# A change to a kernel

A Trainium2 kernel in Tile for eight cores. Each change is traced through the code before it is run; then its result is given, and at the end why.

## The inputs

From the reference program:

~~~python
D_MODEL = 1024
BATCH = 1
SEQ = 1024
DEPTH = 1
N_ATTN_HEADS = 8
HEAD_DIM = 64
ATTN_WIDTH = N_ATTN_HEADS * HEAD_DIM
N_CONV_GROUPS = 8
CONV_GROUP_DIM = 64
CONV_WIDTH = N_CONV_GROUPS * CONV_GROUP_DIM
CONV_KSIZE = 3
D_FF = 2816
Q_BLOCK = 128
N_SUBLAYERS = 3
N_MOD = 3
EPS = 1e-6
FFN_RES_WEIGHT = 0.5
MIX_IN_WIDTH = 3 * CONV_WIDTH + 3 * ATTN_WIDTH + 2 * D_MODEL
kernel_name = "hybrid_shortconv_stickbreaking_macaron_block"
_drawn_inputs = setup_float32
def setup_float32(seed: int = 0) -> dict:
    key = jax.random.key(0)
    ks = jax.random.split(key, 24)
    f32 = jnp.float32
    L, D = DEPTH, D_MODEL
    def nrm(k, shape, s):
        return jax.random.normal(k, shape, f32) * s
    return {
        "x": nrm(ks[0], (BATCH, SEQ, D), 1.0),
        "c": nrm(ks[1], (BATCH, D), 1.0),
        "w_ada": nrm(ks[2], (L, D, N_SUBLAYERS * N_MOD * D), 0.5 * D ** -0.5),
        "b_ada": nrm(ks[3], (L, N_SUBLAYERS * N_MOD * D), 0.02),
        "norm1_g": 1.0 + nrm(ks[4], (L, D), 0.02),
        "ffn1_w_gu": nrm(ks[5], (L, D, 2 * D_FF), D ** -0.5),
        "ffn1_w_down": nrm(ks[6], (L, D_FF, D), D_FF ** -0.5),
        "norm2_g": 1.0 + nrm(ks[7], (L, D), 0.02),
        "w_mix_in": nrm(ks[8], (L, D, MIX_IN_WIDTH), D ** -0.5),
        "b_merge": nrm(ks[9], (L, 2, D), 0.02),
        "conv_w": nrm(ks[10], (L, CONV_KSIZE, CONV_WIDTH), CONV_KSIZE ** -0.5),
        "w_conv_out": nrm(ks[11], (L, CONV_WIDTH, D), CONV_WIDTH ** -0.5),
        "w_attn_out": nrm(ks[12], (L, ATTN_WIDTH, D), ATTN_WIDTH ** -0.5),
        "w_out": nrm(ks[13], (L, D, D), D ** -0.5),
        "norm3_g": 1.0 + nrm(ks[14], (L, D), 0.02),
        "ffn2_w_gu": nrm(ks[15], (L, D, 2 * D_FF), D ** -0.5),
        "ffn2_w_down": nrm(ks[16], (L, D_FF, D), D_FF ** -0.5),
        "final_g": 1.0 + nrm(ks[17], (D,), 0.02),
    }
def setup_float32(seed=0):
    import zlib
    import numpy as np
    out = dict(_drawn_inputs(seed))
    spreads = {}
    factors = {'norm1_g': 8.0,
     'norm2_g': 7.217,
     'b_merge': 8.0,
     'norm3_g': 64.0,
     'final_g': 8.093,
     'w_attn_out': 3.04}
    for name, (base, spread) in spreads.items():
        noise = np.random.default_rng([zlib.crc32(name.encode()), seed]).standard_normal(out[name].shape)
        drawn = base * np.exp(spread * noise) if base else spread * noise
        out[name] = __import__('jax').numpy.asarray(drawn.astype(out[name].dtype))
    for name, factor in factors.items():
        out[name] = (out[name] * factor).astype(out[name].dtype)
    return out
def setup_inputs():
    return {k: jnp.asarray(v).astype(jnp.bfloat16) for k, v in setup_float32(0).items()}
~~~

## The kernel

This version passes the check below. Parts that the changes do not touch are left out, as marked.

~~~python
import contextlib
import itertools
import concourse.bass as bass
import concourse.tile as tile
from concourse import mybir
BF = mybir.dt.bfloat16
F32 = mybir.dt.float32
ALU = mybir.AluOpType
AF = mybir.ActivationFunctionType
AX = mybir.AxisListType
GROUPS = [list(range(8))]
ALL = ("core_a", "core_b", "hbm")
P = 128
H = 64
EPS = 1e-6
HS = 2816 // 8
HT = ((0, 128), (128, 128), (256, 96))
# ... lines 18 to 26 left out
def kernel(tc, ins, outs):
# ... lines 28 to 32 left out
    def load(out, in_, depth=0, eng=None, after=None):
        i = (eng or nc.sync).dma_start(out=out, in_=in_)
        prev = [after] if after is not None else []
        if depth:
            if len(paced) >= depth:
                prev.append(paced[-depth])
            paced.append(i)
# ... lines 40 to 44 left out
    with (
        tc.sbuf_pool(name="wp", bufs=1) as wp,
        tc.sbuf_pool(name="ap", bufs=1) as ap,
        tc.sbuf_pool(name="sp", bufs=3) as sp,
        tc.psum_pool(name="pb", bufs=4) as pb,
        tc.psum_pool(name="pa", bufs=2) as pa,
        tc.manual_schedule(engines={mybir.EngineType.PE, mybir.EngineType.Activation, mybir.EngineType.DVE,
                                    mybir.EngineType.SP}),
    ):
# ... lines 54 to 56 left out
        def exchange(name, dst, sems, hold=None):
            if hold is not None:
                tc.hold_ready_signals(GROUPS, sent_by[hold].ins, stream=name)
            with tc.collective(replica_groups=GROUPS, shared_outs=[d[:] for d in dst], sems=sems, stream=name) as cc:
                with tc.issue_after(sent_by[order[-1]].ins) if order else contextlib.nullcontext():
                    yield cc
            sent_by[name] = cc.last_trigger
            order.append(name)
        def b1(name, shape=None, dt=F32):
            return pb.tile(shape or [P, 512], dt, name=name, tag="b1")
        def b2(name):
            return pa.tile([P, 1024], F32, name=name, tag="b2")
# ... lines 69 to 73 left out
        wada = wp.tile([P, 9216], BF, name="wada", tag="Wg")
# ... lines 75 to 77 left out
        for i, nm in enumerate(("norm1_g", "norm2_g", "norm3_g")):
# ... lines 79 to 83 left out
        def load_gu(nm, tag, depth=0):
            w = wp.tile([P, 8, 2, HS], BF, name=nm + "_s", tag=tag)
            src = ins[nm][0, :, :].rearrange("(k p) (g n) -> p k g n", p=P, g=2)
            for k in range(8):
                load(w[:, k, :, :], src[:, k, :, bass.ds(pid * HS, HS)], depth)
            return w
        def load_dn(nm, tag, depth=0):
            w = wp.tile([P, 3, 1024], BF, name=nm + "_s", tag=tag)
# ... lines 92 to 96 left out
        D = 3
        wgu1 = load_gu("ffn1_w_gu", "wgu1")
        wd1 = load_dn("ffn1_w_down", "wd1", D)
        for i in range(2048, 9216, 1024):
            load(wada[:, i:i + 1024], ins["w_ada"][0, :, i:i + 1024], D)
        ident = ap.tile([P, P], BF, name="ident")
        nc.gpsimd.memset(ident[:], 0.0)
        nc.gpsimd.affine_select(out=ident[:], in_=ident[:], pattern=[[-1, P]], compare_op=ALU.not_equal,
# ... lines 105 to 109 left out
        ones = ap.tile([P, P], BF, name="ones")
        nc.vector.memset(ones[:], 1.0)
# ... lines 112 to 120 left out
        nc.vector.tensor_copy(hmask[:], hsel[:, bass.ds(pidv % 2, 1)])
# ... lines 122 to 130 left out
        def warm(n, bank=b1):
            ps = bank("warm")
            for i in range(n):
                nc.tensor.matmul(ps[:, 0:512].rearrange("p (a b) -> p a b", a=4), lhsT=zer[:],
# ... lines 135 to 137 left out
        def ada_mm(lo, hi, tag):
            ps = b1("psada" + tag)
            for j in range(lo, hi):
                nc.tensor.matmul(ps[:, 2 * (j - lo):2 * (j - lo) + 2], lhsT=wada[:, j * P:(j + 1) * P], rhs=chl[:],
                                 start=True, stop=True)
            return lo, hi, tag, ps
        def ada_send(lo, hi, tag, ps, hold=None):
            n = hi - lo
            mine = ap.tile([P, n], F32, name="mine" + tag)
            mr = nc.vector.tensor_reduce(mine[:], ps[:, 0:2 * n].rearrange("p (n t) -> p n t", t=2), AX.X, ALU.add)
            every = ap.tile([P, 8, n], F32, name="every" + tag)
            with exchange("ada" + tag, [every], 1, hold) as cc:
                recv = cc.sems[0]
                inc = cc.remote_dma_broadcast_einops(every[:], mine[:], remote_sem=recv, repeat="R p f -> S p R f")
                cc.wait_inc(recv, inc, acquire=[every[:]])
            return lo, hi, every, mr
        def ada_sum(lo, hi, every, sent):
            red = ap.tile([P, hi - lo], F32, name="red%d" % lo)
            nc.vector.tensor_reduce(red[:], every[:].rearrange("p r f -> p f r"), AX.X, ALU.add)
            nc.vector.tensor_tensor(mod[:, lo:hi], red[:], vecT[:, lo:hi], ALU.add)
        def gscale(i):
            gs = ap.tile([P, 8], F32, name="gs%d" % i)
            nc.vector.scalar_tensor_tensor(gs[:], in0=mod[:, 24 * i + 8:24 * i + 16], scalar=1.0,
                                           in1=vecT[:, 72 + 8 * i:80 + 8 * i], op0=ALU.add, op1=ALU.mult)
            return gs
        def gate_half(i):
            gh = ap.tile([P, 8], F32, name="gh%d" % i)
            nc.vector.tensor_scalar(gh[:], mod[:, 24 * i + 16:24 * i + 24], 0.5, None, ALU.mult)
            return gh
        nc.scalar.activation(scr[:], epst[:], AF.Silu)
        junk = sp.tile([P, 1024], BF, name="junk", tag="w2", bufs=2)
        ssq = ap.tile([P, 2], F32, name="ssq")
        nc.scalar.activation(junk[:, 512:1024], xr[:, 512:1024], AF.Square, accum_out=ssq[:, 1:2])
        nc.vector.tensor_tensor_reduce(junk[:, 0:512], xr[:, 0:512], xr[:, 0:512], 1.0, 0.0, ALU.mult, ALU.add, ssq[:, 0:1])
        ms = ap.tile([P, 1], F32, name="ms")
        nc.vector.tensor_tensor(ms[:], ssq[:, 0:1], ssq[:, 1:2], ALU.add)
        nc.vector.tensor_scalar(ms[:], ms[:], 1.0 / 1024, EPS, ALU.mult, ALU.add)
# ... lines 175 to 183 left out
        psv = b1("psv", [P, P], BF)
        nc.tensor.transpose(psv[:, 0:124], vec[0:124, :], ident[0:124, 0:124])
        xn = ap.tile([P, 1024], BF, name="xn", tag="t1")
        nc.vector.tensor_scalar(xn[:], xr[:], inv1[:, 0:1], None, ALU.mult)
# ... lines 188 to 191 left out
        for c in range(2):
            pst = b1("pst", [P, 512], BF)
            for d in range(4):
                nc.tensor.transpose(pst[:, d * P:(d + 1) * P], xn[:, (4 * c + d) * P:(4 * c + d + 1) * P], ident[:])
            (nc.vector.tensor_copy, nc.scalar.copy)[c](xnf[:, c * 512:(c + 1) * 512], pst[:])
        xT = ap.tile([P, 8, P], BF, name="xT")
        pst2 = b1("pst2", [P, 1024], BF)
        for d in range(8):
            nc.tensor.transpose(pst2[:, d * P:(d + 1) * P], xr[:, d * P:(d + 1) * P], ident[:])
        nc.scalar.copy(xT[:].rearrange("p a b -> p (a b)"), pst2[:])
        psf = b1("psf", [P, 8], BF)
        nc.tensor.transpose(psf[:], fgr[:], ident[0:8, 0:8])
# ... lines 204 to 208 left out
        def gather(src, dst, n, chunks, name, hold=None):
            m = 8 // chunks
            with exchange(name, [dst[:, n, :, :, :]], chunks, hold) as cc:
                incs = []
                for i in range(chunks):
                    s = slice(i * m, (i + 1) * m)
                    incs.append(cc.remote_dma_broadcast_einops(
                        dst[:, n, s, :, :], src[:, s, n * H:(n + 1) * H], remote_sem=cc.sems[i],
                        repeat="R p k f -> S p k R f"))
                for i in range(chunks):
                    cc.wait_inc(cc.sems[i], incs[i], acquire=[dst[:, n, i * m:(i + 1) * m, :, :]])
        xna = ap.tile([P, 2, 8, 8, H], BF, name="xna", tag="A2")
        gather(xnT, xna, 0, 4, "xg0")
        scp = ap.tile([P, 1], F32, name="scp")
        with tc.issue_after(sent_by["xg0"].ins):
            nc.gpsimd.tensor_copy(scp[:], hsel[:, bass.ds(pidg % 2, 1)])
        def mod1(n, k):
            v = xna[:, n, k, :, :].rearrange("p r f -> p (r f)")
            nc.vector.tensor_scalar(v, v, gs1[:, k:k + 1], mod[:, k:k + 1], ALU.mult, ALU.add)
        def table(func, after):
            nc.scalar.activation(scr[0:after.shape[0], :], after, func, scale=0.0, bias=epst[0:after.shape[0], :])
        def rows(n):
            return slice(n * H, (n + 1) * H)
        def cols(v, m, f):
            return v.unsqueeze(2).broadcast_to([P, m, f])
        def gate_up(u, wgu, hT, n, t, hooks={}, split=1, bias=None):
            h0, hn = HT[t]
            pg, pu = b1("pg"), b1("pu")
            for g, ps in ((0, pg), (1, pu)):
                for k in range(8):
                    nc.tensor.matmul(ps[0:hn, :], lhsT=wgu[:, k, g, h0:h0 + hn],
                                     rhs=u[:, n, k, :, :].rearrange("p r f -> p (r f)"), start=k == 0, stop=k == 7)
                    if (g, k) in hooks:
                        hooks[g, k]()
            silu_mul(hT, n, t, pg, pu, bias, split)
        def silu_mul(hT, n, t, pg, pu, bias=None, split=1, inv=None):
            hn = HT[t][1]
            sg = sp.tile([P, 1024], F32, name="sg", tag="spf", bufs=2)
            f = H // split
            if inv is not None:
                nc.vector.tensor_tensor(sg[0:hn, 0:512], pg[0:hn, :], inv[0:hn, :], ALU.mult)
                nc.vector.tensor_tensor(sg[0:hn, 512:1024], pu[0:hn, :], inv[0:hn, :], ALU.mult)
                pg, pu = sg[:, 0:512], sg[:, 512:1024]
            for q in range(split):
                def part(v):
                    return v.rearrange("p (r f) -> p r f", f=H)[:, :, q * f:(q + 1) * f]
                o, g, u, s = part(hT[0:hn, t, n, :]), part(pg[0:hn, :]), part(pu[0:hn, :]), part(sg[0:hn, 0:512])
                if bias is None:
                    nc.scalar.activation(s, g, AF.Silu)
                    nc.vector.tensor_tensor(o, u, s, ALU.mult)
                else:
                    nc.scalar.activation(s, g, AF.Silu, bias=bias[0:hn, 2 * t:2 * t + 1])
                    nc.vector.scalar_tensor_tensor(o, in0=u, scalar=bias[0:hn, 2 * t + 1:2 * t + 2], in1=s,
                                                   op0=ALU.add, op1=ALU.mult)
        def gate_up_first(u, wgu, hT, ready=None, hook=None, bias=None, inv=None):
            ps = [[b1("pg"), b1("pu")] for t in range(2)]
            for k in range(8):
                if ready is not None:
                    ready(k)
                for t in range(2):
                    for g in range(2):
                        nc.tensor.matmul(ps[t][g][:], lhsT=wgu[:, k, g, t * P:(t + 1) * P],
                                         rhs=u[:, 0, k, :, :].rearrange("p r f -> p (r f)"), start=k == 0, stop=k == 7)
                if hook is not None:
                    hook(k)
            for t in range(2):
                silu_mul(hT, 0, t, *ps[t], bias=bias, inv=inv)
            pgu = b2("pgu")
            for g in range(2):
                for k in range(8):
# ... lines 279 to 321 stand in the diff
            add(*last)
        def residual_pe(n, recv, h, hprev, gh, sq, d0):
            ys = b1("ys", [P, 2, H])
            for d in range(2):
                for i in range(8):
                    nc.tensor.matmul(ys[:, d, :], lhsT=ident[:], rhs=recv[:, n, d0 + d, i, :], start=i == 0, stop=i == 7)
            def rest():
                for d in range(2):
                    nc.vector.scalar_tensor_tensor(h[:, d0 + d, rows(n)], in0=ys[:, d, :], scalar=gh[:, d0 + d:d0 + d + 1],
                                                   in1=hprev[:, d0 + d, rows(n)], op0=ALU.mult, op1=ALU.add)
                nc.scalar.activation(sq[:, d0:d0 + 2, :], h[:, d0:d0 + 2, rows(n)], AF.Square)
            return rest
        def new_sq():
            return sp.tile([P, 8, H], BF, name="sq", tag="sq", bufs=2)
        def scaled(h, gs, rs):
            f = rs.stop - rs.start
            t = sp.tile([P, 8, f], F32, name="hn", tag="w2", bufs=2)
            nc.vector.tensor_tensor(t[:], h[:, :, rs], cols(gs[:], 8, f), ALU.mult)
            return t
        def inverse_rms(sq, inv, rs, after=None):
            f = rs.stop - rs.start
            pss = b2("pss")
            for d in range(8):
                nc.tensor.matmul(pss[:, 0:f], lhsT=ones[:], rhs=sq[:, d, :], start=d == 0, stop=d == 7)
            rt = sp.tile([P, H], F32, name="rt", tag="rt", bufs=2)
            nc.scalar.activation(rt[:, 0:f], pss[:, 0:f], AF.Sqrt, scale=1.0 / 1024, bias=epst[:])
            if after is not None:
                table(after, rt[:, 0:1])
            nc.vector.reciprocal(inv[:, rs], rt[:, 0:f])
        def modulated(n, t, inv, i, u, m=4):
            for c in range(0, 8, m):
                uc = u[:, c:c + m, rows(n)]
                w = uc
                if i is not None:
                    w = sp.tile([P, m, H], F32, name="mw", tag="ccs", bufs=2)[:]
                nc.vector.tensor_tensor(w, t[:, c:c + m, :], inv[:, rows(n)].unsqueeze(1).broadcast_to([P, m, H]), ALU.mult)
                if i is not None:
                    nc.vector.tensor_tensor(uc, w, cols(mod[:, 24 * i + c:24 * i + c + m], m, H), ALU.add)
        h1 = ap.tile([P, 8, P], F32, name="h1", tag="hA")
        u2 = ap.tile([P, 8, P], BF, name="u2", tag="umod")
        inv2 = ap.tile([P, P], F32, name="inv2")
        hT1 = ap.tile([P, 3, 2, 512], BF, name="hT1", tag="hT")
        recv1 = ap.tile([P, 2, 8, 8, H], BF, name="recv1", tag="A4")
        gate_up_first(xna, wgu1, hT1, ready=lambda k: mod1(0, k))
# ... lines 366 to 372 stand in the diff
        shl = ap.tile([P, 8, 2], BF, name="shl")
        nc.vector.tensor_copy(shl[:, :, 0], mod[:, 48:56])
        nc.vector.tensor_tensor(shl[:, :, 1], mod[:, 48:56], shl[:, :, 0], ALU.subtract)
        for k in range(8):
# ... lines 377 to 392 stand in the diff
            load(wcv[:, k, :], wmi[:, k, 0:1536], 2, after=sent if k == 1 else None)
        wqk = wp.tile([P, 8, 1024], BF, name="wqk", tag="Wqkv_a")
        for k in range(8):
            load(wqk[:, k, :], wmi[:, k, 1536:2560], D)
        wv = wp.tile([P, 8, 512], BF, name="wv", tag="Wqkv_b")
        for k in range(0, 8, 2):
            load(wv[:, k:k + 2, :], wmi[:, k:k + 2, 2560:3072], D, after=copies[7] if k == 4 else None)
        wgt = wp.tile([P, 8, 2048], BF, name="wgt", tag="Wg")
        for g in range(2):
            for k in range(8):
                load(wgt[:, k, g * 1024:(g + 1) * 1024], wmi[:, k, 3072 + g * 1024:4096 + g * 1024], D,
                     )
        def column(ps, w, c0, c, n):
            for k in range(8):
                nc.tensor.matmul(ps[:, c, :], lhsT=w[:, k, c0 + c * P:c0 + (c + 1) * P],
                                 rhs=u2[:, k, rows(n)], start=k == 0, stop=k == 7)
        vc = ap.tile([P, 4, P + 2], F32, name="vc")
        cbs = ap.tile([P, 4, P], F32, name="cbs")
        def conv_steps(n):
            pcc = b1("pcc", [P, 8, H])
            for c in range(8):
                column(pcc, wcv, 512, c, n)
            ccs = sp.tile([P, 4, H], F32, name="ccs", tag="ccs", bufs=2)
            nc.scalar.copy(ccs[:], pcc[:, 0:4, :])
            yield lambda: nc.vector.tensor_tensor(vc[:, :, 2 + n * H:2 + (n + 1) * H], pcc[:, 4:8, :], ccs[:], ALU.mult)
            pcb = b1("pcb", [P, 4, H])
            for c in range(4):
                column(pcb, wcv, 0, c, n)
                if c == 3:
                    nc.scalar.copy(cbs[:, :, rows(n)], pcb[:])
                yield
        th = ap.tile([P, 16, P], F32, name="th")
        def gate_steps(n):
            for g in range(2):
                pgt = b1("pgt", [P, 8, H])
                for c in range(8):
                    column(pgt, wgt, g * 1024, c, n)
                    if c == 7:
                        yield lambda g=g, pgt=pgt: nc.vector.tensor_tensor(
                            th[:, 8 * g:8 * g + 8, rows(n)], pgt[:], cols(vecT[:, 96 + 8 * g:104 + 8 * g], 8, H), ALU.add)
                    else:
                        yield
        def gate_tanh(gs, n):
            t = th[:, gs, rows(n)]
            nc.scalar.activation(t, t, AF.Tanh, scale=0.5)
        qks = ap.tile([P, 2, 4, 2, P], BF, name="qks", tag="hB")
        def qk_in(n):
            ps = [b1("pqk", [P, 4, H]) for g in range(2)]
            for g in (1, 0):
                for c in range(4):
                    column(ps[g], wqk, 512 * g, c, n)
                    yield
            nc.scalar.copy(qks[:, 1, :, :, rows(n)], ps[1][:].unsqueeze(2).broadcast_to([P, 4, 2, H]))
            nc.vector.tensor_copy(qks[:, 0, :, :, rows(n)], ps[0][:].unsqueeze(2).broadcast_to([P, 4, 2, H]))
        def step(g, n):
            for _ in range(n):
                next(g, None)
# ... lines 450 to 456 stand in the diff
        rest = residual_pe(1, recv1, h1, xT, gh1, sq, 6)
        step(conv0, 3)
        rest()
        hs = scaled(h1, gs2, rows(1))
        qk0 = qk_in(0)
        step(qk0, 2)
        inverse_rms(sq, inv2, rows(1), AF.Softplus)
        step(qk0, 6)
        modulated(1, hs, inv2, 1, u2)
        vc0()
        step(qk0, 1)
        for _ in qk_in(1):
            pass
        pv = b1("pv")
        for k in range(8):
            nc.tensor.matmul(pv[:], lhsT=u2[:, k, :], rhs=wv[:, k, :], start=k == 0, stop=k == 7)
        vs = ap.tile([P, 8, 64], BF, name="vs")
        vsc = nc.vector.tensor_copy(vs[:].rearrange("p a b -> p (a b)"), pv[:])
        qt = ap.tile([P, 8, P], BF, name="qt", tag="t0")
        kt = ap.tile([P, 8, P], BF, name="kt", tag="t1")
        vh = ap.tile([P, 8, 64], BF, name="vh")
        with exchange("qkv", [qt, kt, vh], 3, "d10") as cc:
            incs = []
            for i, (dst, src) in enumerate(((kt, qks[:, 1, :, :, :]), (qt, qks[:, 0, :, :, :]), (vh, vs[:]))):
                s = src.rearrange("p c t f -> p (c t) f") if i < 2 else src
                incs.append(cc.remote_dma_broadcast_einops(dst[:], s, remote_sem=cc.sems[i], rearrange="R p S f -> S p R f"))
            for i, dst in enumerate((kt, qt, vh)):
                cc.wait_inc(cc.sems[i], incs[i], acquire=[dst[:]])
# ... lines 485 to 490 left out
        wout = [wp.tile([P, 4, 1024], BF, name="wout0", tag="wgu1"), wp.tile([P, 4, 1024], BF, name="wout1", tag="wd1")]
# ... lines 492 to 494 left out
        wgu2 = load_gu("ffn2_w_gu", "Wqkv_a", 5)
        wd2 = load_dn("ffn2_w_down", "Wqkv_b", 4)
        qf = qt[:].rearrange("p r f -> p (r f)")
        kz = ap.tile([P, 1024], BF, name="kz", tag="t2")
        nc.vector.tensor_scalar(kz[:], kt[:].rearrange("p r f -> p (r f)"), hmask[:, 0:1], None, ALU.mult)
# ... lines 500 to 505 left out
        with exchange("halo", [halo[:, 1:9, :]], 1, "d11") as cc:
            i0 = cc.remote_dma_broadcast_einops(halo[:, 1:9, :], hal[:].rearrange("p a b -> p (a b)"),
                                                remote_sem=cc.sems[0], repeat="R p f -> S p R f")
            cc.wait_inc(cc.sems[0], i0, acquire=[halo[:, 1:9, :]])
# ... lines 510 to 519 left out
        att = wp.tile([P, 4608 + 4 * 1024], BF, name="att", tag="Wconv")
# ... lines 521 to 528 left out
        def gates(n):
            for _ in range(n):
                evac = next(fill, None)
                if evac is not None:
                    late.append(evac)
# ... lines 534 to 536 left out
        ct = [sp.tile([P, 4, P], F32, name="ct", tag="w2", bufs=2) for i in range(2)]
        yc = ap.tile([P, 4, P], BF, name="yc")
        def tap(i):
            w = vecT[:, 112 + 4 * i:116 + 4 * i].unsqueeze(2).broadcast_to([P, 4, P])
            return nc.gpsimd.tensor_tensor(ct[min(i, 1)][:], vc[:, :, i:P + i], w, ALU.mult)
        def first():
            nc.gpsimd.tensor_copy(vc[:, :, 0:2], halo[:, bass.ds(pidg, 1), :].rearrange("p o (a b) -> p (o a) b", a=4))
            return tap(0)
        def acc():
            return nc.gpsimd.tensor_tensor(ct[0][:], ct[0][:], ct[1][:], ALU.add)
        conv_ops = [first, lambda: tap(1), acc, lambda: tap(2), acc]
        conv_done = []
        def pool_after(cast):
            with tc.issue_after(cast.ins):
                conv_done.append(conv_ops.pop(0)())
        for j in range(7, -1, -1):
            lo = j * P
            ps = b2("pz")
            for a, b in segs(lo):
                diag = a == lo
                nc.tensor.matmul(ps[:, a:b], lhsT=kz[:, lo:lo + P], rhs=qf[:, a:b], start=True, stop=not diag)
                if diag:
                    nc.tensor.matmul(ps[:, a:b], lhsT=ident[:], rhs=maskn[:], start=False, stop=True)
            spf = sp.tile([P, 1024], F32, name="spf", tag="spf", bufs=2)
            nc.scalar.activation(spf[:, lo:1024], ps[:, lo:1024], AF.Softplus, scale=0.125)
            nc.vector.scalar_tensor_tensor(dt(j, lo, 1024), in0=ps[:, lo:1024], scalar=0.125, in1=spf[:, lo:1024],
                                           op0=ALU.mult, op1=ALU.subtract)
            evacuate()
            with tc.issue_after(conv_done[-1].ins) if conv_done else contextlib.nullcontext():
                cast = nc.gpsimd.tensor_copy(spt(j, lo, 1024), spf[:, lo:1024])
            if j > 0:
                nc.vector.tensor_copy(sall(j - 1, lo, lo + P), spt(j, lo, lo + P))
                if j < 7:
# ... lines 570 to 576 stand in the diff
            nc.tensor.matmul(po[n][:], lhsT=zer[:], rhs=qf[:, n * 512:(n + 1) * 512], start=True, stop=False)
        walk = (5, 4, 3, 2, 1, 0, 6, 7)
        def exponent(i):
            j = walk[i]
            lo = j * P
            ps = b2("pe")
            for a, b in segs(lo):
                if a > lo:
                    nc.tensor.matmul(ps[:, a:b], lhsT=neg1[:], rhs=sall(j, a, b), start=True, stop=False)
                nc.tensor.matmul(ps[:, a:b], lhsT=tri[:], rhs=spt(j, a, b), start=a == lo, stop=True)
            at = att[:, 4608 + (i % 4) * 1024:5632 + (i % 4) * 1024]
            arg = sp.tile([P, 1024], F32, name="arg", tag="spf", bufs=2)
            nc.vector.tensor_tensor(arg[:, lo:1024], ps[:, lo:1024], dt(j, lo, 1024), ALU.add)
            nc.scalar.activation(at[:, lo:1024], arg[:, lo:1024], AF.Exp)
            return at
        def weighted(i, at):
            j = walk[i]
            for a, b in banks(j * P):
                n = a // 512
                nc.tensor.matmul(po[n][:, a - n * 512:b - n * 512], lhsT=vv[:, j, :, :].rearrange("p a b -> p (a b)"),
                                 rhs=at[:, a:b], start=False, stop=j == (0, 7)[n])
        gate_tanh(slice(0, 16), 0)
        ats = [exponent(0)]
        gates(5)
        ats.append(exponent(1))
        evacuate()
        for i in range(2, 8):
# ... lines 604 to 610 stand in the diff
        with tc.issue_after(conv_done[-1].ins):
            nc.gpsimd.tensor_tensor(yc[:], cbs[:], ct[0][:], ALU.mult)
        def outproj(w, y, n, d0, name):
            ps = b1(name, [P, 4, H])
            for d in range(4):
                for k in range(4):
                    nc.tensor.matmul(ps[:, d, :], lhsT=w[:, k, (d0 + d) * P:(d0 + d + 1) * P], rhs=y[:, k, rows(n)],
                                     start=k == 0, stop=k == 3)
            return ps
        def gated(g, d0, ps, n):
            t = th[:, 8 * g + d0:8 * g + d0 + 4, rows(n)]
            nc.vector.scalar_tensor_tensor(t, in0=t, scalar=1.0, in1=ps[:], op0=ALU.add, op1=ALU.mult)
        def conv_out(n):
            for d0 in (0, 4):
                gated(0, d0, outproj(wco, yc, n, d0, "pya"), n)
        os_ = ap.tile([P, 8, P], BF, name="os_", tag="t2")
        of = os_[:].rearrange("p a b -> p (a b)")
        nc.scalar.copy(of[:, 0:512], po[0][:])
        weighted(7, ats[7])
        nc.vector.tensor_copy(of[:, 512:1024], po[1][:])
        gate_tanh(slice(8, 16), 1)
        og = ap.tile([P, 8, P], BF, name="og", tag="t0")
        with exchange("og", [og], 1) as cc:
            i0 = cc.remote_dma_broadcast_einops(og[:], os_[:], remote_sem=cc.sems[0], rearrange="R p S f -> S p R f")
            cc.wait_inc(cc.sems[0], i0, acquire=[og[:]])
        og2 = ap.tile([P, 4, P], BF, name="og2")
        ogv = og[:].rearrange("p (a t) f -> p a t f", t=2)
        conv_out(0)
        nc.vector.tensor_copy(og2[0:64, :, :], ogv[0:64, :, 0, :])
        nc.vector.tensor_copy(og2[64:128, :, :], ogv[64:128, :, 1, :])
        conv_out(1)
        bias3 = ap.tile([P, 6], F32, name="bias3")
        def shift_bias(ts):
            ps = pa.tile([P, 4, 2], F32, name="psb", tag="b2")
            hn = HT[ts[-1]][1]
            for i, t in enumerate(ts):
                for g in range(2):
                    for k in range(8):
                        nc.tensor.matmul(ps[0:hn, 2 * i + g, :], lhsT=wgu2[:, k, g, t * P:t * P + hn], rhs=shl[:, k, :],
# ... lines 650 to 656 stand in the diff
        u3a = wp.tile([P, 2, 8, 8, H], BF, name="u3a", tag="Wconv")
        mg = ap.tile([P, 8, P], BF, name="mg", tag="t1")
        def merged(n, d0):
            gated(1, d0, outproj(wao, og2, n, d0, "pyb"), n)
            (nc.vector, nc.gpsimd)[n].tensor_tensor(mg[:, d0:d0 + 4, rows(n)], th[:, d0:d0 + 4, rows(n)], th[:, 8 + d0:12 + d0, rows(n)], ALU.add)
        hs1 = sp.tile([P, 8, H], F32, name="hn", tag="w2", bufs=2)
        inva = ap.tile([P, 8, H], F32, name="inva", tag="t2")
        sqs = [new_sq() for n in range(2)]
        def mixed(n, d0):
            pw = b1("pw", [P, 4, H])
            for d in range(d0, d0 + 4):
                for k in range(8):
                    nc.tensor.matmul(pw[:, d - d0, :], lhsT=wout[k // 4][:, k % 4, d * P:(d + 1) * P],
                                     rhs=mg[:, k, rows(n)], start=k == 0, stop=k == 7)
            hd = h2[:, d0:d0 + 4, rows(n)]
            def rest():
                w = sp.tile([P, 4, H], F32, name="rw", tag="ccs", bufs=2)
                nc.vector.tensor_tensor(w[:], pw[:], cols(gh2[:, d0:d0 + 4], 4, H), ALU.mult)
                nc.vector.tensor_tensor(hd, w[:], h1[:, d0:d0 + 4, rows(n)], ALU.add)
                nc.scalar.activation(sqs[n][:, d0:d0 + 4, :], hd, AF.Square)
            def scale():
                o = u3[:, d0:d0 + 4, rows(0)] if n == 0 else hs1[:, d0:d0 + 4, :]
                nc.vector.tensor_tensor(o, hd, cols(gs3[:, d0:d0 + 4], 4, H), ALU.mult)
            return rest, scale
        for n in range(2):
            for d0 in (0, 4):
                merged(n, d0)
        table(AF.Sqrt, mg[:, 0, 0:1])
        ms = [mixed(0, 0), mixed(0, 4)]
        for f in ms:
            f[0]()
            f[1]()
        gather(u3, u3a, 0, 4, "ug0", "og")
        ms = [mixed(1, 0), mixed(1, 4)]
        for f in ms:
            f[0]()
        inverse_rms(sqs[0], inv3, rows(0))
        with exchange("inv", [inva], 1, "og") as cc:
            i0 = cc.remote_dma_broadcast_einops(inva[:], inv3[:, rows(0)], remote_sem=cc.sems[0], repeat="R p f -> S p R f")
# ... lines 696 to 716 stand in the diff
                table(after, rt[0:f, 0:1])
            nc.vector.reciprocal(rt[0:f, 1:2], rt[0:f, 0:1])
            def send():
                orow = sp.tile([H, 1024], BF, name="orow", tag="w2", bufs=2)
                for c in range(2):
                    pt = b1("pt", [P, 512], BF)
                    for d in range(4):
                        nc.tensor.transpose(pt[0:f, d * P:(d + 1) * P], oT[:, 4 * c + d, rs], ident[:])
                    if c == 0:
                        nc.vector.tensor_scalar(orow[0:f, 0:512], pt[0:f, :], rt[0:f, 1:2], None, ALU.mult)
                    else:
                        nc.scalar.activation(orow[0:f, 512:1024], pt[0:f, :], AF.Copy, scale=rt[0:f, 1:2])
                with exchange("out%d" % i, [oall[i]], 1, "d21a" if i else "ug1") as cc:
                    i0 = cc.remote_dma_broadcast_einops(oall[i][:], orow[0:f, :], remote_sem=cc.sems[0], repeat="R p f -> S p R f")
# ... lines 731 to 807 stand in the diff
~~~

## The check

Each version is built for the chip and then run in the instruction-level simulator with its race detector on. The run must end, and the outputs must be finite and agree with the reference within bounds. A version can fail by a data race, a semaphore race, a deadlock, NaN or inf, wrong values, a read of memory that it has not written, or a refusal by the build. The simulator fills memory that was never written with NaN and refuses most reads of bytes that still belong to an earlier tile. Tile gives a tile its slot at its first write; tiles of one tag take their slots in the order in which the code first writes them, while other ready work may be reordered; a deadlock over slots is found when the kernel is built.

## Change 1, to the kernel above

~~~diff
--- before.py
+++ after.py
@@ -279,43 +279,43 @@
                     nc.tensor.matmul(pgu[0:96, g * 512:(g + 1) * 512], lhsT=wgu[:, k, g, 256:352],
                                      rhs=u[:, 0, k, :, :].rearrange("p r f -> p (r f)"), start=k == 0, stop=k == 7)
             silu_mul(hT, 0, 2, pgu[:, 0:512], pgu[:, 512:1024], bias=bias, inv=inv)
-        def down(hT, wd, recv, n, name, hold, hooks={}):
+        def down(hT, wd, rv, n, name, hold, hooks={}, f=H):
             copies = []
-            with exchange(name, [recv[:, n, :, :, :]], 48 if name == "d10" else 8, hold) as cc:
+            with exchange(name, [rv], 48 if name == "d10" else 8, hold) as cc:
                 incs = []
                 pds = {}
                 def mm(d, ts):
                     if d not in pds:
-                        pds[d] = b1("pd")
+                        pds[d] = b1("pd", [P, 8, f])
                     for t in ts:
                         hn = HT[t][1]
-                        nc.tensor.matmul(pds[d][:], lhsT=wd[0:hn, t, d * P:(d + 1) * P], rhs=hT[0:hn, t, n, :],
+                        nc.tensor.matmul(pds[d][:], lhsT=wd[0:hn, t, d * P:(d + 1) * P], rhs=hT[0:hn, t, n, :].rearrange("p (r f) -> p r f", f=H)[:, :, 0:f],
                                          start=t == 0, stop=t == 2)
                 for d in range(4):
                     mm(d, (0, 1))
                 for d in range(8):
                     mm(d, (2,) if d < 4 else (0, 1, 2))
                     pd = pds[d]
-                    part = sp.tile([P, 8, H], BF, name="part", tag="part", bufs=8)
-                    pf = part[:].rearrange("p a b -> p (a b)")
-                    copies.append(nc.scalar.copy(pf, pd[:]))
+                    part = sp.tile([P, 8, f], BF, name="part", tag="part", bufs=8)
+                    copies.append(nc.scalar.copy(part[:], pd[:]))
                     incs.append(cc.remote_dma_broadcast_einops(
-                        recv[:, n, d, :, :], part[:], remote_sem=cc.sems[d], rearrange="R p S f -> S p R f"))
+                        rv[:, d, :, :], part[:], remote_sem=cc.sems[d], rearrange="R p S f -> S p R f"))
                     if d in hooks:
                         hooks[d]()
                 for d in range(8):
-                    cc.wait_inc(cc.sems[d], incs[d], acquire=[recv[:, n, d, :, :]])
+                    cc.wait_inc(cc.sems[d], incs[d], acquire=[rv[:, d, :, :]])
             return copies
-        def residual(n, recv, h, hprev, gh, sq, ds):
+        def residual(rs, rv, h, hprev, gh, sq, ds):
+            f = rs.stop - rs.start
             def add(d, ysum):
-                nc.vector.scalar_tensor_tensor(h[:, d, rows(n)], in0=ysum[:], scalar=gh[:, d:d + 1],
-                                               in1=hprev[:, d, rows(n)], op0=ALU.mult, op1=ALU.add)
+                nc.vector.scalar_tensor_tensor(h[:, d, rs], in0=ysum[:], scalar=gh[:, d:d + 1],
+                                               in1=hprev[:, d, rs], op0=ALU.mult, op1=ALU.add)
                 if d % 2:
-                    nc.scalar.activation(sq[:, d - 1:d + 1, :], h[:, d - 1:d + 1, rows(n)], AF.Square)
+                    nc.scalar.activation(sq[:, d - 1:d + 1, 0:f], h[:, d - 1:d + 1, rs], AF.Square)
             last = None
             for d in ds:
-                ysum = sp.tile([P, H], F32, name="ysum", tag="ysum", bufs=3)
-                nc.vector.tensor_reduce(ysum[:], recv[:, n, d, :, :].rearrange("p r f -> p f r"), AX.X, ALU.add)
+                ysum = sp.tile([P, f], F32, name="ysum", tag="ysum", bufs=3)
+                nc.vector.tensor_reduce(ysum[:], rv[:, d, :, :].rearrange("p r f -> p f r"), AX.X, ALU.add)
                 if last is not None:
                     add(*last)
                 last = (d, ysum)
@@ -366,7 +366,7 @@
         ada_b = ada_send(*ada_mm(16, 72, "b"), hold="xg0")
         sent = ada_b[3]
         gather(xnT, xna, 1, 4, "xg1", "xg0")
-        down(hT1, wd1, recv1, 0, "d10", "xg0")
+        down(hT1, wd1, recv1[:, 0, :, :, :], 0, "d10", "xg0")
         ada_sum(*ada_b)
         gh1, gh2, gh3 = gate_half(0), gate_half(1), gate_half(2)
         gs2, gs3 = gscale(1), gscale(2)
@@ -377,16 +377,16 @@
             mod1(1, k)
         gate_up(xna, wgu1, hT1, 1, 0)
         sq = new_sq()
-        residual(0, recv1, h1, xT, gh1, sq, range(0, 4))
+        residual(rows(0), recv1[:, 0, :, :, :], h1, xT, gh1, sq, range(0, 4))
         gate_up(xna, wgu1, hT1, 1, 1)
-        residual(0, recv1, h1, xT, gh1, sq, range(4, 8))
+        residual(rows(0), recv1[:, 0, :, :, :], h1, xT, gh1, sq, range(4, 8))
         hs = scaled(h1, gs2, rows(0))
         gate_up(xna, wgu1, hT1, 1, 2)
         table(AF.Sqrt, hT1[0:96, 2, 1, 0:1])
         def norm2_first():
             inverse_rms(sq, inv2, rows(0))
             modulated(0, hs, inv2, 1, u2)
-        copies = down(hT1, wd1, recv1, 1, "d11", "adab", {0: norm2_first})
+        copies = down(hT1, wd1, recv1[:, 1, :, :, :], 1, "d11", "adab", {0: norm2_first})
         wmi = ins["w_mix_in"][0, :, :].rearrange("(k p) n -> p k n", p=P)
         wcv = wp.tile([P, 8, 1536], BF, name="wcv", tag="Wconv")
         for k in range(8):
@@ -450,7 +450,7 @@
         sq = new_sq()
         conv0 = conv_steps(0)
         vc0 = next(conv0)
-        residual(1, recv1, h1, xT, gh1, sq, range(4))
+        residual(rows(1), recv1[:, 1, :, :, :], h1, xT, gh1, sq, range(4))
         rest = residual_pe(1, recv1, h1, xT, gh1, sq, 4)
         step(conv0, 2)
         rest()
@@ -570,7 +570,7 @@
                     nc.vector.tensor_tensor(sall(j - 1, lo + P, 1024), sall(j, lo + P, 1024), spt(j, lo + P, 1024), ALU.add)
             if j < 5:
                 pool_after(cast)
-            gates((0, 2, 2, 3, 4, 4, 5, 0)[7 - j])
+            gates((0, 2, 2, 3, 4, 5, 4, 0)[7 - j])
         table(AF.Exp, spf[:, 0:1])
         po = [b1("po0"), b1("po1")]
         for n in range(2):
@@ -604,7 +604,7 @@
             gates((1, 1, 1, 1, 1, 2)[i - 2])
             ats.append(exponent(i))
             weighted(i - 2, ats[i - 2])
-            if i == 5:
+            if i == 3:
                 gate_tanh(slice(0, 8), 1)
         evacuate()
         weighted(6, ats[6])
@@ -650,7 +650,7 @@
                                          start=k == 0, stop=k == 7)
             n = 2 * len(ts)
             return lambda: nc.vector.tensor_reduce(bias3[0:hn, 2 * ts[0]:2 * ts[0] + n], ps[0:hn, 0:n, :], AX.X, ALU.add)
-        sb01 = shift_bias((0, 1))
+        sbs = [shift_bias((0, 1)), shift_bias((2,))]
         h2 = ap.tile([P, 8, P], F32, name="h2", tag="hB")
         inv3 = ap.tile([P, P], F32, name="inv3")
         u3 = ap.tile([P, 8, P], BF, name="u3", tag="t0")
@@ -696,21 +696,22 @@
             cc.wait_inc(cc.sems[0], i0, acquire=[inva[:]])
         for f in ms:
             f[1]()
-        sb01()
+        for f in sbs:
+            f()
         hT2 = ap.tile([P, 3, 2, 512], BF, name="hT2", tag="hT")
         recv2 = ap.tile([P, 2, 8, 8, H], BF, name="recv2", tag="A4")
         h3 = ap.tile([P, 8, P], F32, name="h3", tag="hA")
         inv4 = ap.tile([P, P], F32, name="inv4")
         oT = ap.tile([P, 8, P], BF, name="oT", tag="t2")
-        oall = [wp.tile([H, 8, 1024], BF, name="oall0", tag="Wg"), wp.tile([32, 8, 1024], BF, name="oall1", tag="Wconv"),
-                wp.tile([32, 8, 1024], BF, name="oall2", tag="Wqkv_a")]
+        oall = [wp.tile([H, 8, 1024], BF, name="oall0", tag="Wg"), wp.tile([40, 8, 1024], BF, name="oall1", tag="Wconv"),
+                wp.tile([24, 8, 1024], BF, name="oall2", tag="Wqkv_a")]
         outv = outs[0][0, :, :].rearrange("(r p) d -> p r d", p=P)
         def write_out(i, sq, rs, after=None):
             f = rs.stop - rs.start
             nc.vector.tensor_tensor(oT[:, :, rs], h3[:, :, rs], cols(fgT[:], 8, f), ALU.mult)
             pss = b2("pso")
             for d in range(8):
-                nc.tensor.matmul(pss[0:f, 0:1], lhsT=sq[:, d, :], rhs=ones[:, 0:1], start=d == 0, stop=d == 7)
+                nc.tensor.matmul(pss[0:f, 0:1], lhsT=sq[:, d, 0:f], rhs=ones[:, 0:1], start=d == 0, stop=d == 7)
             rt = sp.tile([P, H], F32, name="rt", tag="rt", bufs=2)
             nc.scalar.activation(rt[0:f, 0:1], pss[0:f, 0:1], AF.Sqrt, scale=1.0 / 1024, bias=epst[0:f, :])
             if after is not None:
@@ -731,77 +732,65 @@
                     cc.wait_inc(cc.sems[0], i0, acquire=[oall[i][:]])
                 nc.sync.dma_start(out=outv[rs], in_=oall[i][:])
             return send
-        def down4(q, name, between):
-            rv = recv2[:, 1, :, :, :].rearrange("p d r f -> p (d r f)")[:, q * 2048:(q + 1) * 2048]
-            rv = rv.rearrange("p (c r e f) -> p c r e f", c=4, r=8, e=2)
-            with exchange(name, [rv], 4, "ug1") as cc:
+        F0 = 40
+        F1 = H - F0
+        r21 = recv2[:, 1, :, :, :].rearrange("p d r f -> p (d r f)")
+        ra = r21[:, 0:64 * F0].rearrange("p (d r f) -> p d r f", d=8, r=8)
+        rb = r21[:, 64 * F0:64 * H].rearrange("p (c r e f) -> p c r e f", c=4, r=8, e=2)
+        def down_last(name, between):
+            with exchange(name, [rb], 4, "ug1") as cc:
                 incs = []
-                pds = [b1("pd"), b1("pd")]
-                def mm(c, e, ts):
-                    d = 2 * c + e
-                    for t in ts:
-                        hn = HT[t][1]
-                        nc.tensor.matmul(pds[c][:, e * 256:(e + 1) * 256], lhsT=wd2[0:hn, t, d * P:(d + 1) * P],
-                                         rhs=hT2[0:hn, t, 1, :].rearrange("p (r f) -> p r f", f=H)[:, :, q * 32:(q + 1) * 32],
-                                         start=t == 0, stop=t == 2)
-                mm(0, 0, (0, 1))
-                mm(1, 0, (0, 1))
                 for c in range(4):
-                    if c >= 2:
-                        pds.append(b1("pd"))
-                    mm(c, 0, (2,) if c < 2 else (0, 1, 2))
-                    mm(c, 1, (0, 1, 2))
-                    pd = pds[c]
-                    part = sp.tile([P, 8, 2, 32], BF, name="part", tag="part", bufs=8)
-                    nc.scalar.copy(part[:], pd[:].rearrange("p (e r f) -> p r e f", e=2, r=8))
+                    pd = b1("pd", [P, 2, 8, F1])
+                    for e in range(2):
+                        d = 2 * c + e
+                        for t in range(3):
+                            hn = HT[t][1]
+                            nc.tensor.matmul(pd[:, e, :, :], lhsT=wd2[0:hn, t, d * P:(d + 1) * P],
+                                             rhs=hT2[0:hn, t, 1, :].rearrange("p (r f) -> p r f", f=H)[:, :, F0:H],
+                                             start=t == 0, stop=t == 2)
+                    part = sp.tile([P, 8, 2, F1], BF, name="part", tag="part", bufs=8)
+                    nc.scalar.copy(part[:], pd[:].rearrange("p e r f -> p r e f"))
                     incs.append(cc.remote_dma_broadcast_einops(
-                        rv[:, c, :, :, :], part[:], remote_sem=cc.sems[c], rearrange="R p S e f -> S p R e f"))
+                        rb[:, c, :, :, :], part[:], remote_sem=cc.sems[c], rearrange="R p S e f -> S p R e f"))
                     between(c)
                 for c in range(4):
-                    cc.wait_inc(cc.sems[c], incs[c], acquire=[rv[:, c, :, :, :]])
-            return rv
-        def reduce4(q, rv, c, sq):
-            ys = b1("ys", [P, 2, 32])
-            rs = slice(H + q * 32, H + (q + 1) * 32)
+                    cc.wait_inc(cc.sems[c], incs[c], acquire=[rb[:, c, :, :, :]])
+        def reduce_last(c, sq):
+            ys = b1("ys", [P, 2, F1])
+            rs = slice(H + F0, 2 * H)
             for r in range(8):
-                nc.tensor.matmul(ys[:].rearrange("p a b -> p (a b)"), lhsT=ident[:], rhs=rv[:, c, r, :, :].rearrange("p e f -> p (e f)"),
+                nc.tensor.matmul(ys[:].rearrange("p a b -> p (a b)"), lhsT=ident[:], rhs=rb[:, c, r, :, :].rearrange("p e f -> p (e f)"),
                                  start=r == 0, stop=r == 7)
             for e in range(2):
                 d = 2 * c + e
                 nc.vector.scalar_tensor_tensor(h3[:, d, rs], in0=ys[:, e, :], scalar=gh3[:, d:d + 1],
                                                in1=h2[:, d, rs], op0=ALU.mult, op1=ALU.add)
-            nc.scalar.activation(sq[:, 2 * c:2 * c + 2, :], h3[:, 2 * c:2 * c + 2, rs], AF.Square)
+            nc.scalar.activation(sq[:, 2 * c:2 * c + 2, 0:F1], h3[:, 2 * c:2 * c + 2, rs], AF.Square)
         def norm3_rest(k):
-            if k == 5:
-                shift_bias((2,))()
             if k != 3:
                 return
             inverse_rms(sqs[1], inv3, rows(1), AF.Silu)
             modulated(1, hs1, inv3, None, u3)
             gather(u3, u3a, 1, 4, "ug1", "og")
         gate_up_first(u3a, wgu2, hT2, hook=norm3_rest, bias=bias3, inv=inva[:].rearrange("p r f -> p (r f)"))
-        down(hT2, wd2, recv2, 0, "d20", "ug0")
+        down(hT2, wd2, recv2[:, 0, :, :, :], 0, "d20", "ug0")
         sq = new_sq()
-        residual(0, recv2, h3, h2, gh3, sq, range(0, 8))
+        residual(rows(0), recv2[:, 0, :, :, :], h3, h2, gh3, sq, range(0, 8))
         gate_up(u3a, wgu2, hT2, 1, 0, bias=bias3)
         emits = []
         gate_up(u3a, wgu2, hT2, 1, 1, {(0, 3): lambda: emits.append(write_out(0, sq, rows(0), AF.Silu)),
                                        (1, 4): lambda: emits[0]()}, bias=bias3)
         gate_up(u3a, wgu2, hT2, 1, 2, split=2, bias=bias3)
         table(AF.Sqrt, hT2[0:96, 2, 1, 0:1])
-        sq4 = [sp.tile([P, 8, 32], BF, name="sq4", tag="sq", bufs=2) for q in range(2)]
-        ra = down4(0, "d21a", lambda c: None)
-        qrs = [slice(H + q * 32, H + (q + 1) * 32) for q in range(2)]
-        sends = []
-        def first_reduce(c):
-            for x in ((0, 1), (2, 3), (), ())[c]:
-                reduce4(0, ra, x, sq4[0])
-            if c == 2:
-                sends.append(write_out(1, sq4[0], qrs[0]))
-        rb = down4(1, "d21b", first_reduce)
-        reduce4(1, rb, 0, sq4[1])
-        reduce4(1, rb, 1, sq4[1])
-        sends[0]()
-        reduce4(1, rb, 2, sq4[1])
-        reduce4(1, rb, 3, sq4[1])
-        write_out(2, sq4[1], qrs[1])()
+        sq4 = [new_sq() for q in range(2)]
+        q0, q1 = slice(H, H + F0), slice(H + F0, 2 * H)
+        down(hT2, wd2, ra, 1, "d21a", "ug1", f=F0)
+        down_last("d21b", lambda c: residual(q0, ra, h3, h2, gh3, sq4[0], range(2 * c, 2 * c + 2)))
+        reduce_last(0, sq4[1])
+        send0 = write_out(1, sq4[0], q0)
+        reduce_last(1, sq4[1])
+        reduce_last(2, sq4[1])
+        send0()
+        reduce_last(3, sq4[1])
+        write_out(2, sq4[1], q1)()
~~~

### Trace

1. The diff in order.
 - `down`: takes a view `rv` and a width `f`; `pd` becomes `[P, 8, f]`, `part` `[P, 8, f]` (tags b1, part).
 - `residual`: takes a row slice and a view; `ysum` `[P, f]`, `sq[..., 0:f]`.
 - The `d10` and `d11` callers pass `recv1[:, n, :, :, :]`.
 - Gate counts in the j loop swap 4,5 for 5,4 at positions 5 and 6; `gate_tanh(slice(0, 8), 1)` moves from i == 5 to i == 3.
 - `sbs` holds two shift-bias results, `(0, 1)` and `(2,)`, both issued early; both reduces run after the `inv` exchange. The k == 5 hook is removed. Tag b2.
 - `oall1`, `oall2` change to 40 and 24 partitions; `write_out` reads `sq[:, d, 0:f]`.
 - `down4`/`reduce4` give way to `down(..., f=F0)`, `down_last`, `reduce_last`; exchange `d21a` has 8 semaphores, not 4.

2. Does the new `down` write the same thing for f = 64? `hT[0:hn, t, n, :]` rearranged to (r, 64) and cut `0:64` is the whole 512 columns, and `pd` is 512 fp32, one bank. `part` is `[P, 8, 64]` as before. `rv[:, d, :, :]` with `rv = recv1[:, 0, :, :, :]` is the former `recv[:, n, d, :, :]`. The wait acquires the same bytes. Equivalent.

3. For f = 40: `pd` is 320 fp32, 1280 bytes, inside one bank. Each d has one group of t = 0, 1, 2 in its own tile; d = 0..3 open with (0, 1) in the four b1 slots and close with (2,). d = 4 needs slot 0, freed by the copy of d = 0, which is issued before it. No cycle here. `part` receives 320 elements from 320.

4. Do `ra` and `rb` overlap? `ra` covers 0..2560 (8·8·40), `rb` 2560..4096, that is 1536 = 4·8·2·24. Disjoint, and the end is exactly 4096, the size of `recv2[:, 1]`. `rb[:, c]` takes `part` `[P, 8, 2, 24]` per sender: S e f against R e f, matching shapes.

5. `down_last`: `pd` is `[P, 2, 8, 24]`, 384 fp32, 1536 bytes. Could the `start` of e = 1 spoil e = 0? The Trainium skill's PSUM page states that `first_mm` clears the written-bits of the whole bank but not the data. The t loop finishes e = 0 before e = 1 starts, so nothing accumulates onto e = 0 afterwards. The copy permutes (e, r, f) to (r, e, f), 384 elements each side. Sound.

6. `residual(q0, ra, ..., range(2c, 2c+2))`: f = 40, `h3[:, d, 64:104]`, and the Square of the pair is issued inside the last `add`. Trips c = 0, 1, 2, 3 cover d = 0..7. `reduce_last` covers columns 104..128, widths 24. `write_out(1, sq4[0], q0)` follows all four, so every byte of `sq4[0][:, :, 0:40]` is written; `sq4[1]` has 0:24 written before its use. Output rows 64..104 and 104..128, 40 and 24 partitions. Closed.

7. The gate moves: counts in the j loop run 0, 2, 4, 7, 11, 16, 20, 20, then `gates(5)` gives 25, and the later ones add 7, 32 in all, the yields of two `gate_steps` (2·2·8). The lines defining `fill` are left out; if it is those two generators, the first half of n = 1 ends at 24, is put in `late` by `gates(5)`, and `evacuate()` runs before the i loop. The tanh at i == 3 would then follow its add. No printed line contradicts this.

8. Now `sbs`. How many b2 slots are there? `pa` has `bufs=2`, and both `b2(name)` and `psb` use `tag="b2"`. Each slot is `[P, 1024]` fp32, 4 KiB; with four 2 KiB b1 slots that fills the 16 KiB of a partition, so two is all. `shift_bias((0, 1))` writes `psb` number one by matmuls on PE; `shift_bias((2,))` writes number two. Their readers are the returned lambdas holding `nc.vector.tensor_reduce(bias3..., ps...)`, not yet issued.

9. What next asks for a b2 slot? `merged` uses b1 (`outproj`), `mixed` uses b1 (`pw`), the gather uses none. Then `inverse_rms(sqs[0], inv3, rows(0))` executes `pss = b2("pss")` and writes it with eight matmuls. That is a third tile of the tag. It needs one `psb` to be released, hence one of the two `tensor_reduce` instructions to have run.

10. Where are those reduces? `for f in sbs: f()` stands after `inverse_rms`, after the `inv` exchange and after `for f in ms: f[1]()`. The manual schedule lists DVE, PE and Activation, so DVE keeps the code's order. Earlier on DVE stands `nc.vector.reciprocal(inv[:, rs], rt[:, 0:f])` from that same `inverse_rms`. It reads `rt`, written by the Sqrt activation from `pss`.

11. The chain: `pss` matmuls wait for a `psb` release; the release waits for a `tensor_reduce` on DVE; that stands behind the reciprocal; the reciprocal waits for `rt`; `rt` waits for `pss`. A closed cycle. Could an earlier tile free a slot instead? Both b2 slots are held by the two `psb` tiles because PE writes them before `pss`; older tiles such as `pe` are already gone by then. Could DVE run the reduce early? Only if the manual order on DVE did not bind, but DVE is named in it.

12. Before the change a single `psb` was pending there, so `pss` had the second slot, and the `(2,)` bias was computed and reduced at once in the k == 5 hook. The change holds both slots across `inverse_rms`.

13. Weighing: the split of the last down projection, its views and its widths close. The b2 cycle needs no particular timing and arises on every schedule, so it should be met when the kernel is built, ahead of any value or race question. The forecast is a deadlock over the b2 slots.

Verdict before the run: it deadlocks (chance of passing: 4 in 100).

### Result

The version deadlocked.

~~~text
concourse.bass_interp.DeadlockException: Deadlock detected!
Tile pss_2065 (needed by I-2066, InstMatmult from kernel.py::345) is waiting for a slot of tag 'b2' of pool 'pa' (bufs=2); all of that tag's slots are held by psb_1767, psb_1800.
If the tiles on a line above must be live at the same time, raise bufs= for their tag or give some of them another tag.
Core 0, ins I-2067, InstMatmult from kernel.py::345 deadlocked waiting for instruction I-2066, InstMatmult from kernel.py::345 to start in instruction I-2067
Core 0, ins I-2068, InstMatmult from kernel.py::345 deadlocked waiting for instruction I-2067, InstMatmult from kernel.py::345 to start in instruction I-2068
Core 0, ins I-2075, InstActivation from kernel.py::347 deadlocked waiting for instruction I-2073, InstMatmult from kernel.py::345 to complete in instruction I-2075
Core 0, ins I-2076, InstReciprocal from kernel.py::350 deadlocked waiting for instruction I-2075, InstActivation from kernel.py::347 to complete in instruction I-2076
Core 0, ins I-2081, InstRemoteDMABroadcastHostgenTriggerAnt from kernel.py::695 deadlocked waiting for instructio
~~~

## Trying a fix

Steps 9 to 11 found it: `pss_2065` is the third tile of tag `b2`, held back by `psb_1767` and `psb_1800`, and I-2076 is the reciprocal ahead of both reduces on DVE. The message is cut after I-2081. A repair must issue a reduce before that `inverse_rms`; moving the loop frees both slots.

~~~diff
--- before.py
+++ after.py
@@ -691,4 +691,6 @@
         for f in ms:
             f[0]()
+        for f in sbs:
+            f()
         inverse_rms(sqs[0], inv3, rows(0))
         with exchange("inv", [inva], 1, "og") as cc:
@@ -697,6 +699,4 @@
         for f in ms:
             f[1]()
-        for f in sbs:
-            f()
         hT2 = ap.tile([P, 3, 2, 512], BF, name="hT2", tag="hT")
         recv2 = ap.tile([P, 2, 8, 8, H], BF, name="recv2", tag="A4")
~~~

Both reduces now need only matmuls that stand before `merged` on PE, and they precede the reciprocal on DVE. Both `b2` slots can therefore be released before `pss`, and later `pss` and `pgu` tiles meet no pending `psb`. No tile or space is added. What remains is what the deadlock hid: the 40 and 24 column split, the eight semaphores of `d21a`, and the earlier tanh, whose `fill` is left out. Their counts close on the printed lines, so a pass is likely. Chance of passing: 86 in 100.

The patched version passed the check.

The pass confirms that running both reduces before `inverse_rms(sqs[0], inv3, rows(0))` cures the fault for the check; the patched version was not run on a chip. Both bias groups are still issued early. Given up is the late place of the reduces: on DVE they now precede that reciprocal and the `f[1]()` scales. Moving one reduce would have freed a slot too. A reduce before `inverse_rms` was not the only repair, as the try says it must be: leaving the `(2,)` group in the k == 5 hook, as before the change, also leaves `pss` a slot, but gives up its early issue. The forecast's doubt about `fill` rested on left-out lines.

## Why change 1 failed

The deciding rule is that tiles of one tag share its `bufs` slots and that a tile takes its slot at its first write, as the check's text says; `bufs=2` in the pool `pa` gives the number. Before the change `sb01` alone was pending across `inverse_rms`, which left the second slot for `pss`, and the `(2,)` group was reduced at once in the k == 5 hook.

On a chip. The build stops while the instructions are being ordered, so no program exists and nothing reaches a chip.

The trace in hindsight. The forecast was right, and steps 8 to 11 decided it. Step 7 rested on left-out lines, since the definitions of `fill` and `evacuate` are not printed; its sums of 20, 25 and 32 recount correctly. The deadlock stopped the check before the last down projection could be judged, but the patched version keeps the gate moves, the 40 and 24 split and its views, and it passed, so the layout of steps 2 to 6 and the doubt of step 7 are settled for this check.

To carry over. When a change issues a producer earlier but leaves its only reader late, count the tiles of that tag held between them against `bufs`, including tiles that helpers such as `inverse_rms` allocate in between. Where the count exceeds `bufs`, it is a deadlock if every reader that would free a slot stands behind work that needs the waiting tile; otherwise the tile only waits.
